# A change to a kernel

A Trainium2 kernel in raw Bass. Each change is traced through the code before it is run; then its result is given, and at the end why.

## The inputs

From the reference program:

~~~python
D_MODEL = 1024
BATCH = 1
SEQ = 512
DEPTH = 2
MLSTM_HEADS = 4
MLSTM_DH = 64
MLSTM_CHUNK = 64
CONV_K = 4
HGRN_HEADS = 4
HGRN_DK = 64
HGRN_DV = 64
HGRN_CHUNK = 32
SWA_Q_HEADS = 8
SWA_KV_HEADS = 2
SWA_DH = 64
WINDOW = 128
ROPE_THETA = 500000.0
ROT_DIM = SWA_DH // 4
D_FF = 4 * D_MODEL
PLE_DIM = 256
EPS = 1e-6
MLSTM_W = MLSTM_HEADS * MLSTM_DH
HGRN_KW = HGRN_HEADS * HGRN_DK
HGRN_VW = HGRN_HEADS * HGRN_DV
SWA_QW = SWA_Q_HEADS * SWA_DH
SWA_KVW = SWA_KV_HEADS * SWA_DH
MIX_W = MLSTM_W + HGRN_VW + SWA_QW
IN_SPLITS = (MLSTM_W, MLSTM_W, MLSTM_W, MLSTM_W, MLSTM_HEADS, MLSTM_HEADS,
             HGRN_KW, HGRN_KW, HGRN_VW, HGRN_VW, SWA_QW, SWA_KVW, SWA_KVW)
IN_W = 4 * MLSTM_W + 2 * MLSTM_HEADS + 2 * HGRN_KW + 2 * HGRN_VW + SWA_QW + 2 * SWA_KVW
N_MEM = 256
HEAD_DIM = 64
ROT_DIM_2 = HEAD_DIM // 4
NEG_INF = -1e30
N_MIXERS = 3
A_HEADS = D_MODEL // HEAD_DIM
A_WIDTH = A_HEADS * HEAD_DIM
A_PATTERNS = ((128, 1), (512, 4), (2048, 16))
A_BLOCK = 64
def setup_inputs(seed=0):
    out = dict(first_inputs(seed))
    for name, value in second_inputs(seed + 1).items():
        if name != "x":
            out[name + "_2"] = value
    return out
def setup_inputs(seed=0):
    import zlib
    import numpy as np
    out = dict(_drawn_inputs(seed))
    spreads = {}
    factors = {'mlstm_conv_b': 6.901,
     'mlstm_norm_g': 3.26,
     'hgrn_lb_logits': 8.0,
     'hgrn_norm_g': 3.203,
     'swa_q_norm_g': 8.0,
     'swa_k_norm_g': 8.0,
     'swa_sinks': 47.648,
     'ple_norm_g': 7.457,
     'ple_post_norm_g': 2.795,
     'b_lam_q1_2': 64.0,
     'b_lam_k1_2': 64.0,
     'b_lam_q2_2': 200.0,
     'b_lam_k2_2': 8.0,
     'b_sub_g_2': 15.405,
     'mix_pre_g_2': 2.777,
     'mix_post_g_2': 3.032,
     'mem_pre_g_2': 3.566,
     'mem_post_g_2': 3.25,
     'ffn_post_g_2': 3.587}
    for name, (base, spread) in spreads.items():
        noise = np.random.default_rng([zlib.crc32(name.encode()), seed]).standard_normal(out[name].shape)
        drawn = base * np.exp(spread * noise) if base else spread * noise
        out[name] = jnp.asarray(drawn.astype(out[name].dtype))
    for name, factor in factors.items():
        out[name] = (out[name] * factor).astype(out[name].dtype)
    return out
~~~

## The kernel

This version passes the check below. Parts that the changes do not touch are left out, as marked.

~~~python
from contextlib import ExitStack
import numpy as np
import concourse.bass as bass
from concourse import mybir
F32 = mybir.dt.float32
F32R = mybir.dt.float32r
I32 = mybir.dt.int32
U8 = mybir.dt.uint8
ALU = mybir.AluOpType
ACT = mybir.ActivationFunctionType
P = 128
S = 512
ST = S // P
D = 1024
DT = D // P
# ... lines 16 to 19 left out
LAYERS = 2
# ... lines 21 to 23 left out
SLOTS = 4
# ... lines 25 to 72 left out
def constants():
# ... lines 74 to 88 left out
    count = (abs(delta) <= 64) * 1 + ((delta % 4 == 0) & (abs(delta) <= 256)) + ((delta % 16 == 0) & (abs(delta) <= 1024))
# ... lines 90 to 100 left out
class Counts:
# ... lines 102 to 105 left out
    def count(self, sem, more=1):
        n = self.n[sem.name] = self.n.get(sem.name, 0) + more
        per = self.per.get(sem.name, 0) if self.reg is not None else 0
        return self.reg * per + n if per else n
# ... lines 110 to 115 left out
    def add(self, sem, more):
# ... lines 117 to 138 left out
def build(nc, dram, out):
    ctx = ExitStack()
    with ctx:
        sem = lambda name: ctx.enter_context(nc.semaphore(name))
# ... lines 143 to 151 left out
        KB = 1024
        x = place("x", [P, DT, S])
        at_a, at_b = region(32 * KB), region(32 * KB)
        a_op = (place("a_hi", [P, DT, S], F32R, at_a), place("a_lo", [P, DT, S], F32R, at_a + 16 * KB))
# ... lines 156 to 189 left out
        root_cols = der[:, 58:62]
# ... lines 191 to 225 left out
        bank = [ctx.enter_context(nc.psum_tensor(f"bank{i}", [P, S], F32)) for i in range(8)]
        SUM_BANK, X_SUM_BANK = 2, 5
# ... lines 228 to 230 left out
        def unit_bank(u):
            return G_BANK[(u + (2 if u >= BLOCK_2 else 1)) % 4]
        loaded, vec_loaded, stored = sem("loaded"), sem("vec_loaded"), sem("stored")
        x_landed = [sem(f"x_landed{k}") for k in range(DT)]
        w_landed = [sem(f"w_landed{i}") for i in range(SLOTS)]
        w_hi_ready, w_lo_ready, unit_done, bank_free = sem("w_hi_ready"), sem("w_lo_ready"), sem("unit_done"), sem("bank_free")
        x_ready, a_hi_ready, a_ready = sem("x_ready"), sem("a_hi_ready"), sem("a_ready")
        h_hi_ready, h_ready = sem("h_hi_ready"), sem("h_ready")
        act_made, f_ready, y_zero = sem("act_made"), sem("f_ready"), sem("y_zero")
        sq_ready, sq_added, sum_ready, root_ready, recip_ready = (
            sem("sq_ready"), sem("sq_added"), sem("sum_ready"), sem("root_ready"), sem("recip_ready"))
        y_squared, x_squared, r_spread = sem("y_squared"), sem("x_squared"), sem("r_spread")
# ... lines 243 to 245 left out
        y_scaled, x_finished = sem("y_scaled"), sem("x_finished")
# ... lines 247 to 275 left out
        def col(name, layer=0, k=0):
            base, width = VCOL[name]
            return vec[:, base + layer * width + k:base + layer * width + k + 1]
# ... lines 279 to 310 left out
        def _(sp):
# ... lines 312 to 318 left out
            def load_rest():
# ... lines 320 to 322 left out
                sp.dma_start(mem[:, :, :], dram["mem"].rearrange("p (a b) -> p a b", a=DT)).then_inc(mem_first_landed, 16)
            for u, (at, kt) in enumerate(STREAM):
                if u >= SLOTS:
                    sp.wait_ge(unit_done, u - SLOTS + 1)
                if kt:
                    sp.dma_start(w_raw[:, u % SLOTS, 0:kt * P], dram["weights"][at, :, 0:kt * P]).then_inc(w_landed[u % SLOTS], 16)
                else:
                    sp.dma_start(w_raw[:, u % SLOTS, :].rearrange("p (n c) -> p n c", n=4),
                                 dram["weights"][at:at + 4, :, 0:2 * P].rearrange("n p c -> p n c")).then_inc(w_landed[u % SLOTS], 16)
# ... lines 332 to 335 left out
            for k in range(DT):
                if k % 2 == 0:
                    sp.wait_ge(x_ready, X_TILES - DT + k // 2 + 1)
                else:
                    sp.wait_ge(x_finished, k // 2 + 1)
                sp.dma_start(out[:, k * S:(k + 1) * S], x[:, k, :]).then_inc(stored, 16)
            sp.wait_ge(stored, 16 * DT)
        @block.tensor
        def _(pe):
            c = Counts(pe)
            mm = pe.matmul
            def unit(op, kt=8, cols=S, ready=None):
                u = c.unit
                pe.wait_ge(w_lo_ready, c.by_unit(u + 1))
                if c.begun(u - 3):
                    pe.wait_ge(bank_free, c.by_unit(u - 3))
                for k in range(kt):
                    if ready is not None:
                        pe.wait_ge(ready, c.count(ready))
                    last = products(u, k, op, kt, cols)
                last.then_inc(unit_done, 1)
# ... lines 357 to 365 left out
            def pair(op, ready, cols=S, at=(None, None), behind=None):
                u = c.unit
                pe.wait_ge(w_lo_ready, u + 2)
                if at[0] is not None and u > 0:
                    pe.wait_ge(bank_free, u)
                elif u - 2 > 0:
                    pe.wait_ge(bank_free, u - 2)
                for k in range(8):
                    pe.wait_ge(ready, c.count(ready))
                    last = products(u, k, op, 8, cols, at=at[0])
                    if k == 7:
                        last.then_inc(unit_done, 1)
                    last = products(u + 1, k, op, 8, cols, at=at[1])
                    if k == 7:
                        last.then_inc(unit_done, 1)
# ... lines 381 to 390 left out
            def y_columns():
                pe.wait_ge(sq_added, c.count(sq_added, 7))
                pe.wait_ge(root_ready, c.groups)
                column_sums(SUM_BANK, sq_sum, True, False)
                pe.wait_ge(y_squared, c.count(y_squared))
                column_sums(SUM_BANK, y[:, 18, :], False, True)
                spread_root(SUM_BANK)
            def x_columns(k):
                for j in ((k - 1,) if 0 < k < 7 else (6, 7) if k == 7 else ()):
                    pe.wait_ge(x_squared, c.count(x_squared))
                    column_sums(X_SUM_BANK, y[:, 8 + j, :], j == 0, j == 7)
            def spread_root(b):
                pe.wait_ge(recip_ready, c.groups)
                for tb in range(ST):
                    last = mm(bank[b][:, qs(tb)], root_cols[:, tb:tb + 1].broadcast_to([P, P]), ident, start=True, stop=True)
                last.then_inc(r_spread, 1)
            def sum_squares(cols=S):
                pe.wait_ge(sq_added, c.count(sq_added, 8))
                if c.groups > 0:
                    pe.wait_ge(root_ready, c.groups)
# ... lines 411 to 413 left out
            def memory():
                pe.wait_ge(lam_made, c.count(lam_made))
                mm(bank[7][:, 0:2], ones.broadcast_to([P, P]), lam_e, start=True, stop=True).then_inc(lam_summed, 1)
            def mix1(l):
# ... lines 418 to 420 left out
                def half():
                    u, h = c.unit, turn_of["half"]
                    n = u - first
                    if h == 0:
                        pe.wait_ge(w_lo_ready, u + 1)
                        if n >= 7:
                            pe.wait_ge(bank_free, u - 1)
                        elif n >= 5:
                            pe.wait_ge(bank_free, first + 4)
                        elif u - 3 > 0:
                            pe.wait_ge(bank_free, u - 3)
                    for k in range(4 * h, 4 * h + 4):
                        last = products(u, k, a, 8, S, at=bank_in(first, u))
                    if h:
                        last.then_inc(unit_done, 1)
# ... lines 436 to 445 left out
                def prepare():
                    pe.wait_ge(gates_made, l + 1)
                    pe.wait_ge(bank_free, first + 5)
                    pe.wait_ge(root_ready, c.groups)
# ... lines 450 to 556 left out
                def window_scores(s):
                    n, j, q = 16 * l + s, s // 4, s % 4
                    if s == 0:
                        pe.wait_ge(g_roped, 5 * (l + 1))
                        pe.wait_ge(h_taken, 32 * (l + 1))
                        pe.wait_ge(bank_free, first + WIN_T)
# ... lines 563 to 590 left out
                def out_begun(tiles):
# ... lines 592 to 595 left out
                    for k in tiles:
                        pe.wait_ge(h_ready, c.count(h_ready))
                        for v_ in range(2):
                            last = products(u + v_, k, operands(1, l)[1], 8, S, order=OUT_ORDER)
                            if k == OUT_ORDER[-1]:
                                last.then_inc(unit_done, 1)
# ... lines 602 to 716 left out
            def ffn1(l):
                a, h = operands(1, l)
                def chunk(first=False):
                    if first:
                        pe.wait_ge(e_taken, 8 * l + 4)
                        pair(a, a_ready)
                        pe.wait_ge(e_taken, 8 * (l + 1))
                        unit(a)
                        sum_squares()
                    for j in range(3 if first else 0, 8):
                        unit(a)
                    for j in range(8):
                        unit(h, ready=h_ready if j == 0 else None)
# ... lines 730 to 733 left out
            def proj(l):
                base = c.unit
                pe.wait_ge(p_ready, c.count(p_ready, 2))
                for part in range(2):
                    u = c.unit
                    pe.wait_ge(w_lo_ready, u + 1)
                    for j in range(4):
                        if part == 0:
                            pe.wait_ge(bank_free, u - 3 + j)
# ... lines 743 to 753 left out
                        last.then_inc(e_made if j < 3 else unit_done, 1)
# ... lines 755 to 763 left out
            def fused(l):
# ... lines 765 to 767 left out
                def half(h):
                    u = c.unit
                    if h == 0:
                        pe.wait_ge(w_lo_ready, u + 1)
                        pe.wait_ge(bank_free, first if u == first + 2 else u - 1)
                    for k in range(4 * h, 4 * h + 4):
                        last = products(u, k, a, 8, S, at=pair_bank(first, u))
                    if h:
                        last.then_inc(unit_done, 1)
# ... lines 777 to 780 left out
                def score(p, q):
                    n = steps + 4 * p + q
                    if q == 0:
                        pe.wait_ge(f_roped, 2 * (pairs + p + 1))
                        if p == 0:
                            pe.wait_ge(bank_free, first + 3)
# ... lines 787 to 815 left out
                def rotate(r, k):
                    pe.wait_ge(bank_free, first + 3 * r + k + 1)
# ... lines 818 to 824 left out
                def values(r):
                    pe.wait_ge(bank_free, first + 3 * r + 3)
# ... lines 827 to 832 left out
                def out_begun(tiles):
                    for k in tiles:
                        u = c.unit
                        if k == 0:
                            pe.wait_ge(w_lo_ready, u + 2)
                            pe.wait_ge(bank_free, first + 3 * PAIRS)
                            if diff:
                                pe.wait_ge(n_applied, 6)
                        pe.wait_ge(h_ready, c.count(h_ready))
                        last = products(u, k, a, 8, S, at=W_BANK[0])
                        if k == 7:
                            last.then_inc(unit_done, 1)
                        last = products(u + 1, k, a, 8, S, at=W_BANK[1])
                        if k == 7:
                            last.then_inc(unit_done, 1)
                            c.unit += 2
                def norm_sums(tiles):
                    pe.wait_ge(n_squared, tiles[-1] + 1)
# ... lines 851 to 854 left out
                def norm_spread(p):
                    pe.wait_ge(n_recip_made, 1 if p < 6 else 2)
                    if p == 0:
                        pe.wait_ge(bank_free, first + 3 * PAIRS)
# ... lines 859 to 943 left out
            def cross(l):
                a, h = operands(2, l)
                first, heads = c.unit, C_HEADS * l
                def half(k0):
                    u = c.unit
                    if k0 == 0:
                        pe.wait_ge(w_lo_ready, u + 1)
                        pe.wait_ge(bank_free, first if u == first + 2 else u - 1)
                    for k in range(k0, k0 + 4):
                        last = products(u, k, a, 8, S, at=pair_bank(first, u))
                    if k0:
                        last.then_inc(unit_done, 1)
                        c.unit += 1
                def values(i):
                    if i == 0:
                        pe.wait_ge(bank_free, first)
# ... lines 960 to 963 left out
                def scores(n):
                    pe.wait_ge(bank_free, first + max(2 * n + 2, 3))
                    if n == 0:
                        pe.wait_ge(root_ready, c.groups)
# ... lines 968 to 994 left out
                def out_begun(tiles):
                    for k in tiles:
                        u = c.unit
                        if k == 0:
                            pe.wait_ge(w_lo_ready, u + 2)
                            pe.wait_ge(bank_free, first + 8)
                        pe.wait_ge(h_ready, c.count(h_ready))
                        last = products(u, k, h, 8, S, at=W_BANK[0])
                        if k == 7:
                            last.then_inc(unit_done, 1)
                        last = products(u + 1, k, h, 8, S, at=W_BANK[1])
                        if k == 7:
                            last.then_inc(unit_done, 1)
# ... lines 1008 to 1043 left out
            def ffn2(l):
                a, h = operands(2, l)
                def chunk(tiles, first=False):
                    if first:
                        pair(a, a_ready, behind=x_columns)
                        unit(a)
                        spread_root(X_SUM_BANK)
                    for _ in range(3 if first else 0, 2 * tiles):
                        unit(a)
                    unit(h, kt=tiles, ready=h_ready)
                    for _ in range(7):
                        unit(h, kt=tiles)
# ... lines 1056 to 1071 left out
        def _(act):
# ... lines 1073 to 1075 left out
            def split_hi():
# ... lines 1077 to 1079 left out
                act.wait_ge(w_landed[u % SLOTS], c.by_unit(16 * (u // SLOTS + 1), 4))
                if c.begun(u - SLOTS + 1):
                    act.wait_ge(unit_done, c.by_unit(u - SLOTS + 1))
                f(w_hi[:, u % SLOTS, 0:widths[u]], w_raw[:, u % SLOTS, 0:widths[u]], ACT.Copy).then_inc(w_hi_ready, 1)
                c.next += 1
            def step(work=None):
                if work is not None:
                    work(c.unit)
                if c.next < c.unit + SLOTS:
                    split_hi()
                c.unit += 1
# ... lines 1091 to 1100 left out
            def root_of_columns(b):
                act.wait_ge(sum_ready, c.count(sum_ready))
                act.wait_ge(recip_ready, c.groups)
                c.groups += 1
                f(root_cols, bank[b][:, 0:ST], ACT.Sqrt, bias=eps, scale=1.0 / D).then_inc(root_ready, 1)
# ... lines 1106 to 1109 left out
            def taken(u):
                act.wait_ge(bank_free, c.by_unit(u + 1))
            def square(src, cols=S):
# ... lines 1113 to 1115 left out
                f(sq[:, n % 2, 0:cols], src, ACT.Square).then_inc(sq_ready, 1)
                c.squares += 1
            def root_of_mean(cols=S):
                act.wait_ge(sum_ready, c.count(sum_ready))
                if c.groups > 0:
                    act.wait_ge(recip_ready, c.groups)
                c.groups += 1
                f(root[:, 0:cols], bank[SUM_BANK][:, 0:cols], ACT.Sqrt, bias=eps, scale=1.0 / D).then_inc(root_ready, 1)
            def round_x(dst, k, gain, squared=True):
                act.wait_ge(x_ready, c.count(x_ready))
                f(dst[0][:, k, :], x[:, k, :], ACT.Copy, scale=gain).then_inc(a_hi_ready, 1)
                if squared:
                    square(x[:, k, :])
            def load(l):
                act.wait_ge(vec_loaded, 16)
                act.wait_ge(lam_made, c.count(lam_made))
                load_sqrt()
                for k in range(DT):
                    act.wait_ge(x_landed[k], 16)
                    f(a_op[0][:, k, :], x[:, k, :], ACT.Copy, scale=col("in_g", 0, k)).then_inc(a_hi_ready, 1)
# ... lines 1136 to 1151 left out
            def tables(stack):
                act.wait_ge(angles_made, c.count(angles_made))
                f(sin_t[:, :], ang[stack - 1][:, 0, :], ACT.Sin)
                f(cos_t[:, :], ang[stack - 1][:, 2, :], ACT.Sin, bias=half_pi, scale=-1.0)
            def mix1(l):
                first = c.unit
                def finish(n):
                    act.wait_ge(bank_free, first + n + 1)
# ... lines 1160 to 1227 left out
                def squares(tiles, srcs):
                    for t, src in zip(tiles, srcs):
                        f(y[:, t, :], src, ACT.Square).then_inc(g_sq, 1)
# ... lines 1231 to 1392 left out
            def out1(l):
# ... lines 1394 to 1396 left out
                act.wait_ge(ple_landed, c.count(ple_landed, 16))
                for k in range(2):
                    f(p_hi[:, k, :], ple[:, k, :], ACT.Copy).then_inc(p_hi_ready, 1)
                for k in range(8):
                    step(lambda u: round_x(a, k, col("mlp_g", l, k)))
# ... lines 1402 to 1411 left out
            def ffn1(l):
                a, h = operands(1, l)
                def chunk(first=False, last=False):
                    for j in range(8):
                        def hidden(u):
                            taken(u)
                            f(y[:, 20 + j % 2, :], y[:, 16 + j % 2, :], ACT.Square)
                            f(h[0][:, j, :], y[:, 16 + j % 2, :], ACT.Square).then_inc(h_hi_ready, 1)
                        step(hidden)
                        if first and j == 2:
                            root_of_mean()
                    for k in range(8):
                        step((lambda u: round_x(a, k, col("ple_g", l, k))) if last else None)
                ahead(c.unit + 3)
                chunk(first=True)
                with c.loop(FFN1_CHUNKS - 2, {}, 16):
                    chunk()
                if l == 1:
                    tables(2)
                chunk(last=True)
            def gate(l):
                h = operands(1, l)[1]
                ahead(c.unit + 3)
                root_of_mean()
                for k in range(8):
                    def sigmoid(u):
                        taken(u)
                        f(y[:, k, :], y[:, k, :], ACT.Sigmoid).then_inc(act_made, 1)
                    step(sigmoid)
                    if k > 1:
                        round_x(h, k - 2, next_gain(l, k - 2))
                load_sqrt()
                for k in (6, 7):
                    round_x(h, k, next_gain(l, k))
            def next_gain(l, k):
                return col("in_g", l + 1, k) if l + 1 < LAYERS else col("mix_pre", 0, k)
            def out2(l, mixed=False):
# ... lines 1449 to 1459 stand in the diff
                            f(b_op[0][:, j, 0:MEM], mem[:, j, :], ACT.Copy, scale=col("mem_kv", l, j)).then_inc(h_hi_ready, 1)
                    step(squares)
            def post(name):
                root_of_columns(SUM_BANK)
                for k in range(8):
                    if name is not None:
                        round_x(a_op, k, col(name[0], name[1], k), squared=False)
                        f(y[:, 8 + k, :], x[:, k, :], ACT.Square).then_inc(x_squared, 1)
            def ahead(limit):
                for _ in range(c.next, limit + 1):
                    split_hi()
            def fused(l):
                first, pairs, steps = c.unit, PAIRS * l, 4 * PAIRS * l
                diff = l == 1
# ... lines 1474 to 1491 left out
                def out_rounded(tiles):
                    for k in tiles:
# ... lines 1494 to 1497 left out
                        if k == 0:
                            act.wait_ge(unit_done, first + 3 * PAIRS)
                        round_o(a_op, k)
                def norm_square(p):
                    act.wait_ge(n_clamped, p + 1)
                    f(y[:, 16 + p, :], y[:, 16 + p, :], ACT.Square, scale=2.0 ** -32).then_inc(n_squared, 1)
# ... lines 1504 to 1605 left out
            def ffn2(l):
                h = operands(2, l)[1]
                split_and_root(X_SUM_BANK)
                def chunk(tiles, last=False):
                    for j in range(tiles):
                        def silu(u):
                            taken(u)
                            f(y[:, 19, :], y[:, 16, :], ACT.Silu).then_inc(act_made, 1)
                        def hidden(u):
                            act.wait_ge(f_ready, c.count(f_ready))
                            f(h[0][:, j, :], y[:, 20 + j % 2, :], ACT.Copy).then_inc(h_hi_ready, 1)
                        step(silu)
                        step(hidden)
                    if last:
                        load_sqrt()
                    for k in range(8):
                        def squares(u):
                            taken(u)
                            if k < 7:
                                square(y[:, k, :])
                            else:
                                f(y[:, 18, :], y[:, 7, :], ACT.Square).then_inc(y_squared, 1)
                        step(squares if last else None)
                chunk(8)
                chunk(8)
                chunk(6, last=True)
                post(("mix_pre", l + 1) if l + 1 < LAYERS else None)
            load(0)
            for l in range(LAYERS):
# ... lines 1635 to 1639 left out
            for l in range(LAYERS):
                fused(l)
                out2(l, mixed=True)
                kv(l)
                cross(l)
                out2(l)
                post(("ffn_pre", l))
                ffn2(l)
        @block.vector
        def _(dve):
            c = Counts(dve)
            tt, ts, stt = dve.tensor_tensor, dve.tensor_scalar, dve.scalar_tensor_tensor
            widths = [(kt or 8) * P for _, kt in STREAM]
            def split_lo():
                u = c.next
                if u == UNITS:
                    return
                dve.wait_ge(w_hi_ready, c.by_unit(u + 1))
# ... lines 1658 to 1668 stand in the diff
                for _ in range(c.next, limit + 1):
                    split_lo()
            def split_and_recip(dst, columns=None):
                split_lo()
                if columns is None:
                    recip(dst)
                else:
                    recip_of_columns(dst, columns)
                split_lo()
            def recip_of_columns(dst=None, b=None):
                dve.wait_ge(root_ready, c.count(root_ready))
                dve.reciprocal(root_cols, root_cols).then_inc(recip_ready, 1)
                dve.wait_ge(r_spread, c.count(r_spread))
                if dst is not None:
                    dve.tensor_copy(dst[:, :], bank[b][:, :])
                    dve.drain()
            def recip(dst, cols=S):
                dve.wait_ge(root_ready, c.count(root_ready))
                dve.reciprocal(dst[:, 0:cols], root[:, 0:cols]).then_inc(recip_ready, 1)
                dve.drain()
            def lo_x(dst, k, gain):
                dve.wait_ge(a_hi_ready, c.count(a_hi_ready))
                stt(dst[1][:, k, :], x[:, k, :], gain, f32(dst[0][:, k, :]), ALU.mult, ALU.subtract).then_inc(a_ready, 1)
            def lo_h(h, k, src):
                dve.wait_ge(h_hi_ready, c.count(h_hi_ready))
                tt(h[1][:, k, :], src, f32(h[0][:, k, :]), ALU.subtract).then_inc(h_ready, 1)
            def next_gain(l, k):
                return col("in_g", l + 1, k) if l + 1 < LAYERS else col("mix_pre", 0, k)
            def load(l):
# ... lines 1698 to 1704 left out
                tt(lb[:, 0:2], vec[:, b + 2:b + 4], vec[:, b:b + 2], ALU.subtract)
                b = VCOL["sinks"][0]
                ts(sinks_n[:, :], vec[:, b:b + 8 * LAYERS], -1.0, None, ALU.mult)
                for l in range(LAYERS):
# ... lines 1709 to 1711 left out
                tt(lam_e, vec[:, b:b + 2], vec[:, b + 2:b + 4], ALU.mult)
                dve.drain().then_inc(lam_made, 1)
                tables(1)
                for k in range(DT):
                    lo_x(a_op, k, col("in_g", 0, k))
                    if k == 1:
                        split_lo()
                        split_lo()
            def memory():
                dve.wait_ge(lam_exp, 2)
                ts(lam, lam_e[:, 0:1], lam_e[:, 1:2], float(0.8 - 0.6 * np.exp(-0.3)), ALU.subtract, ALU.add)
                dve.wait_ge(loaded, 48)
                dve.tensor_copy(level[:, :, :].rearrange("p a b -> p (a b)"), o[:, 6:8, :].rearrange("p a b -> p (a b)"))
            def tables(stack):
# ... lines 1726 to 1729 left out
                ts(r, t, col("inv_freq"), None, ALU.mult)
                dve.drain()
                ts(t, r, float(1 / _TWO_PI), MAGIC, ALU.mult, ALU.add)
# ... lines 1733 to 1735 left out
                for part in (C1, C2, C3):
                    stt(r, t, -part, r, ALU.mult, ALU.add)
# ... lines 1738 to 1740 left out
                stt(n, r, -1.0, r, ALU.mult, ALU.max)
                dve.drain().then_inc(angles_made, 1)
            def mix1(l):
                first, made = c.unit, WIN_T * l
                def evict(n):
                    u = c.unit
                    dve.wait_ge(unit_done, u + 1)
                    tt(y[:, n, :], bank[bank_in(first, u)][:, :], r_x[:, :], ALU.mult).then_inc(bank_free, 1)
                    c.unit += 1
# ... lines 1750 to 1782 left out
                def block(i):
# ... lines 1784 to 1789 left out
                    for e in range(2):
                        w = m_w[l][i % 2][:, e, j * P:]
                        dve.wait_ge(m_scored, 2 * (8 * l + i) + e + 1)
                        stt(w, bank[2 + e][:, j * P:], 0.125, w, ALU.mult, ALU.mult).then_inc(m_s_made, 1)
# ... lines 1794 to 1819 left out
                def level_queries(lev):
# ... lines 1821 to 1824 left out
                    tt(q_, q_, y[:, T_HQ:T_HQ + 2, :], ALU.mult).then_inc(h_ops_made, 1)
# ... lines 1826 to 1842 left out
                def apply_memory(j):
                    dve.wait_ge(g_spread, 9 * l + j + 1)
                    t = o[:, j, :]
                    stt(t, bank[7 - j][:, :], col("m_g", l, j), t, ALU.mult, ALU.mult).then_inc(g_applied, 1)
                def apply_window(j):
                    dve.wait_ge(g_spread, 9 * l + 2 + j + 1)
                    t = y[:, (T_SQ, T_SQ + 1, T_SQ + 2, T_SQ + 3, T_SK)[j], :]
                    stt(t, bank[7][:, :], col("q_g", l) if j < 4 else col("k_g", l), t, ALU.mult, ALU.mult).then_inc(g_applied, 1)
                def apply_levels(j):
# ... lines 1852 to 1854 left out
                    stt(t, bank[score_banks(l, 15)[j]][:, :], col("h_g", l, j), t, ALU.mult, ALU.mult).then_inc(g_applied, 1)
                def rope_sin(j):
# ... lines 1857 to 1859 left out
                    tt(r_t1[:, j % 2, :], bank[6][:, :], sin_t[:, :], ALU.mult).then_inc(g_sin, 1)
                def rope_add(j):
# ... lines 1862 to 1864 left out
                    tt(t, t, r_t1[:, j % 2, :], ALU.add).then_inc(g_roped, 1)
# ... lines 1866 to 1997 left out
            def add_to_x(k, final):
                def work(u, b):
                    tt(x[:, k, :], x[:, k, :], b[:, :], ALU.add).then_inc(bank_free, 1)
                    if final is not None:
                        dve.drain().then_inc(x_ready, 1)
                        lo_x(final[0], k, final[1])
                return work
            def out1(l):
# ... lines 2006 to 2008 left out
                for k in range(2):
                    dve.wait_ge(p_hi_ready, c.count(p_hi_ready))
                    tt(p_lo[:, k, :], ple[:, k, :], f32(p_hi[:, k, :]), ALU.subtract).then_inc(p_ready, 1)
                for k in range(8):
                    step(add_to_x(k, (a, col("mlp_g", l, k))))
            def proj(l):
                base = c.unit
                ahead(base + 3)
                for part in range(2):
                    for j in range(4):
                        if j < 3:
                            dve.wait_ge(e_made, c.count(e_made))
                        else:
                            dve.wait_ge(unit_done, c.unit + 1)
                        b = 5 + j if part == 1 and j < 3 else unit_bank(base + j if part == 0 else base)
                        dve.tensor_copy(y[:, 8 + 4 * part + j, :], bank[b][:, :]).then_inc(e_taken, 1)
                    dve.drain().then_inc(bank_free, 1)
# ... lines 2026 to 2028 left out
            def ffn1(l):
                a, h = operands(1, l)
                def chunk(first=False, last=False):
                    for j in range(8):
                        def hidden(u, b):
                            stt(y[:, 16 + j % 2, :], b[:, :], 0.0, r_x[:, :], ALU.max, ALU.mult).then_inc(bank_free, 1)
                            lo_h(h, j, y[:, 20 + j % 2, :])
                        step(hidden)
                        if first and j == 2:
                            recip(r_post)
                    for k in range(8):
                        step(add_to_x(k, (a, col("ple_g", l, k)) if last else None))
                        if first:
                            e = y[:, 8 + k, :]
                            stt(e, e, col("post_g", l, k), r_post[:, :], ALU.mult, ALU.mult)
                ahead(c.unit + 3)
                chunk(first=True)
                with c.loop(FFN1_CHUNKS - 2, {h_hi_ready: 8}, 16):
                    chunk()
                if l == 1:
                    tables(2)
                chunk(last=True)
            def gate(l):
                h = operands(1, l)[1]
                def combine(k):
                    e = y[:, 8 + k, :]
                    dve.wait_ge(act_made, c.since(act_made, k + 1))
                    tt(e, e, y[:, k, :], ALU.mult)
                    dve.drain()
                    tt(x[:, k, :], x[:, k, :], e, ALU.add).then_inc(x_ready, 1)
                ahead(c.unit + 3)
                recip(r_x)
                for k in range(8):
                    def gated(u, b):
                        tt(y[:, k, :], b[:, :], r_x[:, :], ALU.mult).then_inc(bank_free, 1)
                        if k:
                            combine(k - 1)
                    step(gated)
                    if k > 1:
                        lo_x(h, k - 2, next_gain(l, k - 2))
                combine(7)
# ... lines 2070 to 2089 stand in the diff
                            ALU.mult, ALU.subtract).then_inc(h_ready, 1)
            def ahead(limit):
                for _ in range(c.next, limit + 1):
                    split_lo()
            def fused(l):
                first, pairs, steps = c.unit, PAIRS * l, 4 * PAIRS * l
                diff = l == 1
                def evict(r, k):
                    u = c.unit
                    dve.wait_ge(unit_done, u + 1)
                    b, t = bank[pair_bank(first, u)], y[:, 8 * k + r, :]
                    if k == 0:
                        stt(t, b[:, :], 0.125, r_x[:, :], ALU.mult, ALU.mult).then_inc(bank_free, 1)
                    else:
                        tt(t, b[:, :], r_x[:, :], ALU.mult).then_inc(bank_free, 1)
                    c.unit += 1
                def maxima(p, q):
                    n = steps + 4 * p + q
                    for e in range(2):
# ... lines 2109 to 2113 left out
                        else:
                            dve.tensor_tensor_reduce(out=b, in0=b, in1=dil[:, 384 - P * q:896 - P * q], scale=-1.0, scalar=3e38,
                                                     op0=ALU.add, op1=ALU.min, accum_out=s).then_inc(f_max, 1)
                def normalise(p, q):
# ... lines 2118 to 2121 left out
                    dve.reciprocal(d, d)
                    dve.drain()
                    p0, p1 = prob[:, i % 4, :], prob[:, i % 4 + 1, :]
                    if diff:
                        ts(p1, p1, d[:, 1:2], lam, ALU.mult, ALU.mult)
                        dve.drain()
                        stt(p0, p0, d[:, 0:1], p1, ALU.mult, ALU.subtract).then_inc(f_norm, 1)
# ... lines 2129 to 2134 left out
                def rope_sin(r, k):
                    dve.wait_ge(f_rot, 2 * (pairs + r) + k + 1)
                    tt(f_t[:, k, :], bank[F_R][:, :], sin_t[:, :], ALU.mult).then_inc(f_sin, 1)
                def rope_add(r, k):
# ... lines 2139 to 2141 left out
                    tt(t, t, f_t[:, k, :], ALU.add).then_inc(f_roped, 1)
# ... lines 2143 to 2145 left out
                def norm_recip(i, at, columns):
# ... lines 2147 to 2149 left out
                    dve.reciprocal(r, r)
                    ts(kept, bank[F_R][:, 0:columns], 2.0 ** 64, scale, ALU.is_lt, ALU.mult)
                    dve.drain()
                    tt(r, r, kept, ALU.mult)
                    dve.drain().then_inc(n_recip_made, 1)
                def norm_applied(p):
                    dve.wait_ge(n_spread, p + 1)
                    b = W_BANK[p % 2] if p < 6 else (F_R, F_T[0])[p - 6]
                    stt(o[:, p, :], bank[b][:, :], col("sub_g"), o[:, p, :], ALU.mult, ALU.mult).then_inc(n_applied, 1)
                def out_low(tiles):
                    for k in tiles:
                        lo_h(a_op, k, o[:, k, :])
# ... lines 2162 to 2175 left out
                for r in range(1, PAIRS + 1):
# ... lines 2177 to 2179 left out
                    if l == 0 and r == 1:
                        dve.wait_ge(dil_landed, c.count(dil_landed, 16))
# ... lines 2182 to 2234 left out
            def kv(l):
                def scaled(u, b):
                    t = c.pick(u - first, 4)
                    tt(kv_y[:, t, :], b[:, 0:MEM], r_mem[:, :], ALU.mult).then_inc(bank_free, 1)
                first = c.unit
                recip(r_post)
                def post_scaled(k):
                    stt(y[:, k, :], y[:, k, :], col("mix_post", l, k), r_post[:, :], ALU.mult, ALU.mult).then_inc(y_scaled, 1)
                post_scaled(0)
                post_scaled(1)
                for k in range(8):
                    dve.wait_ge(unit_done, c.unit + 1)
                    scaled(c.unit, bank[unit_bank(c.unit)])
                    if k + 2 < 8:
                        post_scaled(k + 2)
                    if c.next < c.unit + SLOTS:
                        split_lo()
                    c.unit += 1
                    if k:
                        lo_x(a_op, k - 1, col("mem_pre", l, k - 1))
                lo_x(a_op, 7, col("mem_pre", l, 7))
                with c.loop(2, {}, 4):
                    for _ in range(4):
                        step(scaled)
            def cross(l):
                first, heads = c.unit, C_HEADS * l
                h = operands(2, l)[1]
                def evict(k):
                    u = c.unit
                    dve.wait_ge(unit_done, u + 1)
                    stt(y[:, k, :], bank[pair_bank(first, u)][:, :], 0.0625, r_x[:, :], ALU.mult, ALU.mult).then_inc(bank_free, 1)
                    c.unit += 1
# ... lines 2267 to 2272 left out
                def normalise(n):
                    for p in range(2):
# ... lines 2275 to 2277 left out
                        dve.reciprocal(d, d)
# ... lines 2279 to 2288 left out
                evict(0)
                evict(1)
                ahead(first + 4)
                evict(2)
# ... lines 2293 to 2296 left out
                evict(3)
# ... lines 2298 to 2300 left out
                evict(4)
                ahead(first + 8)
                low(0)
                evict(5)
                ahead(first + 9)
                low(1)
                maxima(2)
                normalise(2)
                evict(6)
                ahead(first + 10)
                evict(7)
                ahead(first + 11)
                low(2)
                maxima(3)
                normalise(3)
                low(3)
            def ffn2(l):
# ... lines 2318 to 2324 stand in the diff
                        def up(u, b):
                            tt(y[:, 17, :], b[:, :], r_x[:, :], ALU.mult).then_inc(bank_free, 1)
                            dve.drain()
                            dve.wait_ge(act_made, c.count(act_made))
                            tt(y[:, 20 + j % 2, :], y[:, 17, :], y[:, 19, :], ALU.mult).then_inc(f_ready, 1)
                            lo_h(h, j, y[:, 20 + j % 2, :])
# ... lines 2331 to 2341 stand in the diff
                out1(l)
                proj(l)
                ffn1(l)
                gate(l)
            for l in range(LAYERS):
                fused(l)
                out2(l, mixed=True)
# ... lines 2349 to 2355 stand in the diff
            c = Counts(pool)
            def add_squares(cols=S, tiles=8):
                for k in range(tiles):
                    n = c.squares
                    pool.wait_ge(sq_ready, c.count(sq_ready))
                    s = sq[:, n % 2, 0:cols]
                    if k == 0:
                        if c.groups > 0:
                            pool.wait_ge(sum_ready, c.groups)
                        pool.tensor_copy(sq_sum[:, 0:cols], s).then_inc(sq_added, 1)
                    else:
                        pool.tensor_tensor(sq_sum[:, 0:cols], sq_sum[:, 0:cols], s, ALU.add).then_inc(sq_added, 1)
                    pool.drain()
                    c.squares += 1
                c.groups += 1
            def add_scaled(stride=1):
                for k in range(0, DT, stride):
                    pool.wait_ge(y_scaled, c.count(y_scaled, stride) - stride + 1)
                    pool.tensor_tensor(x[:, k, :], x[:, k, :], y[:, k, :], ALU.add).then_inc(x_ready, 1)
# ... lines 2375 to 2395 left out
                if l == 1:
                    pool.dma_start(pos_i[1][:, :], dram["positions_2"].partition_broadcast(P)).then_inc(pos_landed, 16)
                add_squares()
            def fused(l):
                for r in range(PAIRS):
                    for k in range(2):
                        pool.wait_ge(f_rot, 2 * (PAIRS * l + r) + k + 1)
                        t = y[:, 8 * k + r, :]
                        pool.tensor_tensor(t, t, cos_t[:, :], ALU.mult).then_inc(f_cos, 1)
            def out2(l):
                pool.wait_ge(f_taken, PAIRS * (l + 1))
                pool.dma_start(mem[:, :, :], dram["mem"].rearrange("p (a b) -> p a b", a=DT)).then_inc(mem_landed, 16)
                add_squares()
                add_scaled()
                add_squares()
# ... lines 2411 to 2425 stand in the diff
            for l in range(LAYERS):
                mix1(l)
                out1(l)
                add_squares()
                add_squares()
                add_squares()
            pool.wait_ge(x_ready, DT * 3 * LAYERS)
            pool.dma_start(dil[:, :], dram["c_dilated"]).then_inc(dil_landed, 16)
            for l in range(LAYERS):
                fused(l)
                out2(l)
                xo(l)
                ffn2(l)
def tiles(a):
    f, s = a.shape
# ... lines 2441 to 2447 left out
def pack_weights(i):
    out = []
    cols = np.array(win_columns())
    for l in range(LAYERS):
# ... lines 2452 to 2457 left out
    for l in range(LAYERS):
# ... lines 2459 to 2468 left out
def pack_vectors(i):
# ... lines 2470 to 2474 left out
    for l in range(LAYERS):
        put("b_in", l, np.where(cols >= 0, i["b_in"][l][np.maximum(cols, 0)], np.float32(0)).reshape(-1, P).T)
        for name, src in (("in_g", "in_norm_g"), ("mlp_g", "mlp_norm_g"), ("ple_g", "ple_norm_g"), ("post_g", "ple_post_norm_g"),
                          ("conv_b", "mlstm_conv_b"), ("m_g", "mlstm_norm_g"), ("h_g", "hgrn_norm_g"),
                          ("lb_logit", "hgrn_lb_logits"), ("mix_pre", "mix_pre_g_2"), ("mix_post", "mix_post_g_2"),
                          ("mem_pre", "mem_pre_g_2"), ("mem_kv", "mem_kv_g_2"), ("mem_post", "mem_post_g_2"),
                          ("ffn_pre", "ffn_pre_g_2"), ("ffn_post", "ffn_post_g_2")):
# ... lines 2482 to 2495 left out
def kernel(**inputs):
# ... lines 2497 to 2499 left out
    arrays = dict(constants(), weights=pack_weights(i), vec=pack_vectors(i), x=tiles(i["x"][0].T), mem=tiles(i["mem_2"][0].T),
                  ple=np.stack([tiles(i["p"][l, 0].T) for l in range(LAYERS)]),
# ... lines 2502 to 2510 left out
~~~

## The check

Each version is built for the chip and then run in the instruction-level simulator with its race detector on. The run must end, and the outputs must be finite and agree with the reference within bounds. A version can fail by a data race, a semaphore race, a deadlock, NaN or inf, wrong values, a read of memory that it has not written, or a refusal by the build. The simulator fills memory that was never written with NaN and refuses most reads of bytes that still belong to an earlier tile.

## Change 1, to the kernel above

~~~diff
--- before.py
+++ after.py
@@ -1449,11 +1449,12 @@
                 load_sqrt()
                 for k in range(8):
                     def squares(u):
-                        taken(u)
                         if mixed or k < 7:
+                            taken(u)
                             square(y[:, k, :])
                         else:
-                            f(y[:, 18, :], y[:, 7, :], ACT.Square).then_inc(y_squared, 1)
+                            act.wait_ge(unit_done, u + 1)
+                            f(y[:, 18, :], bank[unit_bank(u)][:, :], ACT.Square).then_inc(y_squared, 1)
                         if mixed and k == 4:
                             act.wait_ge(mem_landed, 16 * (l + 1))
                         for j in ((2 * k - 8, 2 * k - 7) if mixed and k >= 4 else ()):
@@ -1658,11 +1659,11 @@
                 w = slice(0, widths[u])
                 tt(w_lo[:, u % SLOTS, w], w_raw[:, u % SLOTS, w], f32(w_hi[:, u % SLOTS, w]), ALU.subtract).then_inc(w_lo_ready, 1)
                 c.next += 1
-            def step(work):
+            def step(work, split=True):
                 u = c.unit
                 dve.wait_ge(unit_done, c.by_unit(u + 1))
                 work(u, bank[unit_bank(u)])
-                if c.next < u + SLOTS:
+                if split and c.next < u + SLOTS:
                     split_lo()
                 c.unit += 1
             def ahead(limit):
@@ -2070,20 +2071,31 @@
                 lo_x(h, 6, next_gain(l, 6))
                 lo_x(h, 7, next_gain(l, 7))
                 c.add(act_made, 8)
-            def post(name, l, gain):
-                recip_of_columns()
+            def post(name, l, gain, split=False):
+                def scaled(k):
+                    return stt(y[:, k, :], y[:, k, :], col(name, l, k), bank[SUM_BANK][:, :], ALU.mult, ALU.mult)
+                dve.wait_ge(root_ready, c.count(root_ready))
+                dve.reciprocal(root_cols, root_cols).then_inc(recip_ready, 1)
+                if split:
+                    split_lo()
+                dve.wait_ge(r_spread, c.count(r_spread))
+                if gain is None:
+                    for k in range(8):
+                        scaled(k).then_inc(y_scaled, 1)
+                        if k % 2 == 1:
+                            dve.drain()
+                            tt(x[:, k, :], x[:, k, :], y[:, k, :], ALU.add).then_inc(x_finished, 1)
+                    return
+                scaled(0)
                 for k in range(8):
-                    stt(y[:, k, :], y[:, k, :], col(name, l, k), bank[SUM_BANK][:, :], ALU.mult, ALU.mult).then_inc(y_scaled, 1)
-                    if gain is None and k % 2 == 1:
-                        dve.drain()
-                        tt(x[:, k, :], x[:, k, :], y[:, k, :], ALU.add).then_inc(x_finished, 1)
-                    if gain is not None and k >= 3:
-                        lo_x(a_op, k - 3, col(gain[0], gain[1], k - 3))
-                for k in range(5, 8) if gain is not None else ():
+                    dve.drain()
+                    tt(x[:, k, :], x[:, k, :], y[:, k, :], ALU.add).then_inc(x_ready, 1)
+                    if k + 1 < 8:
+                        scaled(k + 1)
                     lo_x(a_op, k, col(gain[0], gain[1], k))
             def out2(l, mixed=False):
                 for k in range(8):
-                    step(lambda u, b: dve.tensor_copy(y[:, k, :], b[:, :]).then_inc(bank_free, 1))
+                    step(lambda u, b: dve.tensor_copy(y[:, k, :], b[:, :]).then_inc(bank_free, 1), split=mixed or k < 7)
                     for j in ((2 * k - 8, 2 * k - 7) if mixed and k >= 4 else ()):
                         dve.wait_ge(h_hi_ready, c.count(h_hi_ready))
                         stt(b_op[1][:, j, 0:MEM], mem[:, j, :], col("mem_kv", l, j), f32(b_op[0][:, j, 0:MEM]),
@@ -2318,7 +2330,7 @@
                 h = operands(2, l)[1]
                 split_and_recip(r_x, X_SUM_BANK)
                 dve.wait_ge(y_zero, c.count(y_zero))
-                def chunk(tiles):
+                def chunk(tiles, last=False):
                     for j in range(tiles):
                         def gate_(u, b):
                             tt(y[:, 16, :], b[:, :], r_x[:, :], ALU.mult).then_inc(bank_free, 1)
@@ -2331,11 +2343,12 @@
                         step(gate_)
                         step(up)
                     for k in range(8):
-                        step(lambda u, b: tt(y[:, k, :], y[:, k, :], b[:, :], ALU.add).then_inc(bank_free, 1))
+                        step(lambda u, b: tt(y[:, k, :], y[:, k, :], b[:, :], ALU.add).then_inc(bank_free, 1),
+                             split=not last or k < 7)
                 chunk(8)
                 chunk(8)
-                chunk(6)
-                post("ffn_post", l, ("mix_pre", l + 1) if l + 1 < LAYERS else None)
+                chunk(6, last=True)
+                post("ffn_post", l, ("mix_pre", l + 1) if l + 1 < LAYERS else None, split=l + 1 < LAYERS)
             load(0)
             for l in range(LAYERS):
                 mix1(l)
@@ -2349,7 +2362,7 @@
                 kv(l)
                 cross(l)
                 out2(l)
-                post("mem_post", l, ("ffn_pre", l))
+                post("mem_post", l, ("ffn_pre", l), split=True)
                 ffn2(l)
         @block.gpsimd
         def _(pool):
@@ -2411,15 +2424,13 @@
             def xo(l):
                 add_squares(tiles=7)
                 c.groups += 1
-                add_scaled()
-                pool.drain()
+                pool.wait_ge(x_ready, DT * (3 * LAYERS + 3 * l + 2))
                 pool.memset(y[:, 0:8, :], 0.0)
                 pool.drain().then_inc(y_zero, 1)
             def ffn2(l):
                 add_squares(tiles=7)
                 if l + 1 < LAYERS:
                     c.groups += 1
-                    add_scaled()
                 else:
                     add_scaled(2)
             load(0)
~~~

### Trace

1. The hunks, in order.
- ScalarE `out2.squares`: for `k == 7` and not `mixed`, `taken(u)` is replaced by `act.wait_ge(unit_done, u + 1)`, and the Square reads `bank[unit_bank(u)]` (PSUM) instead of `y[:, 7, :]`. It still writes `y[:, 18, :]` and raises `y_squared`.
- VectorE `step`: new argument `split` can skip `split_lo()` (`w_lo`, `w_lo_ready`, `c.next`).
- VectorE `post`: inlines the reciprocal, adds an optional `split_lo()` before the `r_spread` wait, and with a gain does `x += y` itself, raising `x_ready` and no `y_scaled`.
- VectorE `out2`: `split=mixed or k < 7`.
- VectorE `ffn2`: `chunk(6, last=True)` skips the split at `k == 7`; `post` gets `split=l + 1 < LAYERS`.
- Main loop: `post("mem_post", ..., split=True)`.
- GpSimd `xo`: `add_scaled()` and a drain give way to a wait on `x_ready` before the memset of `y[:, 0:8, :]`; GpSimd `ffn2` loses `add_scaled()` for `l = 0`.

2. The new PSUM read, who touches the bank. Let u be the eighth unit of the unmixed `out2(l)`. TensorE ends it with `last.then_inc(unit_done, 1)`, so `unit_done` becomes u + 1. PSUM is a legal ScalarE input, and the write is ordered before the read by `act.wait_ge(unit_done, u + 1)`.
VectorE's `step` for the same unit runs `dve.wait_ge(unit_done, c.by_unit(u + 1))` and then `dve.tensor_copy(y[:, k, :], b[:, :]).then_inc(bank_free, 1)` with `b = bank[unit_bank(u)]`. Both engines take the bank from the same function and the same unit number: with u ≥ `BLOCK_2` it is `G_BANK[(u + 2) % 4]`, all 128 partitions, all 512 columns.

3. Does anything order the two reads? Trips k = 0 to 6 on ScalarE run `taken(u)`, a wait for `bank_free >= u + 1`, and read SBUF; trip 6 therefore waits for VectorE's copy of unit u − 1 only. Trip 7 has lost that wait. Its remaining wait is `unit_done >= u + 1`, met by the very increment that releases VectorE.
In the other direction, VectorE's trip 7 waits on nothing from ScalarE: `y_squared` is waited on only by TensorE in `y_columns`, and the `h_hi_ready` waits sit under `mixed and k >= 4`. Before the change the order came from `taken(u)` and the read of `y[:, 7, :]`. Now ScalarE and VectorE read one bank, the same four quadrants, released together.
The Trainium skill, page "PSUM — Partial Sum Buffer", states that any two different engines on one bank and quadrant at once raise a collision error, ScalarE read against VectorE read included, and that the colliding readers mostly get wrong data. Two reads being harmless in SBUF does not carry over to PSUM. The pair is unordered on every schedule, first in `out2(0)` after `cross(0)`, again at l = 1.

4. Is the bank overwritten under ScalarE's read? `bank_free` reaches u + 1 from VectorE alone. If `unit_bank(u)` is `SUM_BANK`, `column_sums(SUM_BANK, sq_sum, True, False)` in `y_columns` is issued before `pe.wait_ge(y_squared, ...)`; the value of `G_BANK` is in lines left out, so this stays open. Later units are safe: unit u + 4 reuses the bank and needs `a_ready`, which follows `r_spread`, which TensorE raises after its `y_squared` wait.

5. The write to `y[:, 18, :]`. It now starts after `unit_done >= u + 1` rather than `bank_free >= u + 1`. Earlier users of that tile in `cross` are in lines left out; ScalarE's trip 6 has already passed `bank_free >= u`. The value is unchanged, since `y[:, 7, :]` was a plain fp32 copy of the bank.

6. The deferred split. In `out2`, steps k = 1 to 6 split as before and step 7 skips; `post(..., split=True)` supplies that one `split_lo()`, so `w_lo_ready` is level again before `r_spread`. It waits for `w_hi_ready`. ScalarE's `step` runs `work` and then `split_hi()` in trip 7, ahead of `root_of_columns`, and VectorE has already passed `root_ready`, so the wait is met. TensorE between unit u and `spread_root` waits on `sq_added`, `root_ready`, `y_squared`, `recip_ready`, not on `w_lo_ready`. No cycle forms. In `ffn2` at l = 0 the same exchange holds; at l = 1 the split is dropped, and near the stream's end `split_lo` returns at `u == UNITS`. The slot of `w_lo` is free because `split_hi` waited for `unit_done` of the unit four back.

7. The new loop in `post`. k = 0: `scaled(0)`, drain, `x0 += y0` raises `x_ready`, `scaled(1)`, `lo_x(a_op, 0)` waits for `a_hi_ready`, which ScalarE's `round_x` raises after `x_ready`. That round trip orders the read of `x[:, 0, :]` after the add. k = 4 is alike. k = 7: drain, add, no scaling, `lo_x(a_op, 7)`. Each add follows a drain after its `scaled`. The next writes to `bank[SUM_BANK]` and the reads of `y[:, 7, :]` on ScalarE: in `ffn2` the Square of `y[:, 7, :]` precedes `y_squared`, hence `r_spread`, hence `scaled(7)`. The `y[:, 7, :]` pair is closed by `dve.wait_ge(r_spread, ...)`; TensorE's next writes to `bank[SUM_BANK]` come after its `a_ready` waits, the last of them met by `lo_x(a_op, 7)`, which follows `scaled(7)`.

8. `x_ready` counts. The first stack gives `DT * 3 * LAYERS` = 48. Layer 0: GpSimd's `add_scaled()` in `out2` gives 49 to 56, VectorE's `mem_post` 57 to 64; `xo(0)` waits for 8·(6 + 0 + 2) = 64. `ffn_post` gives 65 to 72. Layer 1: 73 to 80 from GpSimd, 81 to 88 from VectorE; `xo(1)` waits for 8·(6 + 3 + 2) = 88. The final four come from `add_scaled(2)`, total 92 as before. The memset at 64 follows the add of tile 7, the last read of `y[:, 0:8, :]` on VectorE's in-order queue.
Can two engines raise `x_ready` at once? VectorE's 57 follows `lo_x(a_op, 7, ...)` in `kv`, which needs 56. GpSimd's 73 waits on `y_scaled` from `kv(1)`, after `post`'s last `lo_x`, which needs 72. The ranges do not interleave.

9. `y_scaled` counts. VectorE now raises 8 in `kv(0)`, 8 in `kv(1)`, 8 in the last `post`. GpSimd waits for 1 to 8, 9 to 16, then 17, 19, 21, 23 with stride 2. Both sides lost the same three groups. The `y_zero` handshake is intact, and `c.groups += 1` stays in both GpSimd functions.

10. Weighing. Steps 6 to 9 close on printed waits and counts. Step 3 does not close: the ScalarE Square of `bank[unit_bank(u)]` and the VectorE copy of the same bank are released by one increment of `unit_done` with nothing between them, a PSUM bank conflict present on every schedule. The possible overwrite of step 4 would be of the same class and no earlier. The forecast is a data race at the eighth unit of the unmixed `out2(0)`.

Verdict before the run: it fails with a data race (chance of passing: 12 in 100).

### Result

The version failed with a data race.

~~~text
PsumBankConflict: PSUM bank conflict (core 0): Activation READ(bank4) and the earlier DVE READ(bank4) both use PSUM bank 4, partitions 0-31, and nothing orders them: the earlier instruction is DVE instruction #1706 and engine Activation is only synchronized with DVE instructions through #1704.
Prior Instruction I-22499 : DVE TensorCopy wait:S[unit_done]>=274 out=[dt.float32@y_57_set+3584:[[12288, 128], [1, 512]]] in=[dt.float32@bank4_set:[[512, 128], [1, 512]]]  update:S[bank_free]++1
Current Instruction I-17967 : ACT Activation wait:S[unit_done]>=274 out=[dt.float32@y_57_set+9216:[[12288, 128], [1, 512]]] in=[dt.float32@bank4_set:[[512, 128], [1, 512]], 0, 1, 0] func=ActivationFunctionType.Square  update:S[y_squared]++1
~~~

## Trying a fix

Step 3 found it: `unit_done` >= 274 (u = 273) releases both the DVE TensorCopy, #1706, and the Activation Square on bank 4. One read must wait. Holding the copy until `y_squared` keeps the Square's early start and delays `bank_free` past both reads.

~~~diff
--- before.py
+++ after.py
@@ -2096,4 +2096,6 @@
             def out2(l, mixed=False):
                 for k in range(8):
+                    if not mixed and k == 7:
+                        dve.wait_ge(y_squared, 2 * l + 1)
                     step(lambda u, b: dve.tensor_copy(y[:, k, :], b[:, :]).then_inc(bank_free, 1), split=mixed or k < 7)
                     for j in ((2 * k - 8, 2 * k - 7) if mixed and k >= 4 else ()):
~~~

The printed code raises `y_squared` once per unmixed `out2` and once per `ffn2`, so the waits are for 1 and 3. The Square needs nothing from VectorE's eighth copy, so no cycle forms. Bank 4 is neither `SUM_BANK` nor `X_SUM_BANK`, which closes step 4. The risks are a `y_squared` increment in left-out lines and a fault in the rewritten `post` that this conflict hid; both look small. Chance of passing: 86 in 100.

The patched version passed the check.

The run confirms that ordering the two reads of bank 4 suffices in the simulator (not run on a chip). "Which closes step 4" reaches too far: bank 4 is the reported unit's, and l = 1 is covered by the passing run alone. The patch cures the fault; it gives up the eighth copy's overlap with the Square. The counts 1 and 3 assume no `y_squared` increment in left-out lines, as the forecast grants.

## Why change 1 failed

The deciding rule is in the Trainium skill, "PSUM — Partial Sum Buffer": two engines on one bank and quadrant at once collide, read against read included. In the passing kernel the Square read `y[:, 7, :]`, which kept ScalarE off the bank there.

By that page, overlapping reads on a chip end in status 1004 and mostly wrong data (not run).

The trace in hindsight. Step 3 decided it, and the message agrees.

Step 4's doubt rested on `G_BANK`, which is left out; the message names bank 4, and `SUM_BANK` is 2, so `column_sums(SUM_BANK, sq_sum, True, False)` does not write under the Square at the reported unit. Step 5 rested on left-out lines of `cross`. The patched version keeps the write to `y[:, 18, :]`, the deferred split and the counts of steps 6 to 9 (64, 88, total 92) unchanged, and the simulator found no second fault there.

To carry over. When an access to a PSUM bank is added or its wait is changed, list every access to that bank, and for any two by different engines that share a 32-partition quadrant find a chain of waits that orders them. A shared wait on the producer orders both readers after the matmul but not against each other, and in PSUM reads by ScalarE and VectorE collide if they meet in one bank and quadrant.
